# A change to a kernel

A Trainium2 kernel in Tile. Each change is traced through the code before it is run; then its result is given, and at the end why.

## The inputs

From the reference program:

~~~python
D_MODEL = 1024
BATCH = 1
SEQ = 512
DEPTH = 1
N_META = 16
BLOCK = 128
LEAD_PAD = BLOCK - N_META
SB_HEAD_DIM = 64
SB_WIDTH = D_MODEL // 2
SB_HEADS = SB_WIDTH // SB_HEAD_DIM
HG_HEAD_DIM = 128
HG_WIDTH = D_MODEL - SB_WIDTH
HG_HEADS = HG_WIDTH // HG_HEAD_DIM
MIX_WIDTH = SB_WIDTH + HG_WIDTH
IN_SPLITS = [SB_WIDTH, SB_WIDTH, SB_WIDTH, HG_WIDTH, HG_WIDTH, HG_WIDTH, HG_WIDTH]
IN_PROJ_WIDTH = sum(IN_SPLITS)
N_GROUPS = 4
EXPERTS_PER_GROUP = 8
N_EXPERTS = N_GROUPS * EXPERTS_PER_GROUP
TOP_K_IN_GROUP = 2
EXPERT_FF = D_MODEL // 2
MOE_BLOCK = 128
EPS = 1e-6
CHUNK = 64
CONV_CH = D_MODEL
CONV_K = 31
D_INNER = 2 * D_MODEL
HEAD_DIM = 64
N_HEADS = D_INNER // HEAD_DIM
N_GROUPS_2 = 8
HEADS_PER_GROUP = N_HEADS // N_GROUPS_2
D_STATE = 128
SSM_CONV_K = 4
XBC_CH = D_INNER + 2 * N_GROUPS_2 * D_STATE
FFN_HIDDEN = ((8 * D_MODEL // 3 + 255) // 256) * 256
RMS_EPS = 1e-6
LN_EPS = 1e-5
OFF_Z = 2 * CONV_CH
OFF_XBC = OFF_Z + D_INNER
OFF_DT = OFF_XBC + XBC_CH
def setup_inputs(seed=0):
    out = dict(first_inputs(seed))
    for name, value in second_inputs(seed + 1).items():
        if name != "x":
            out[name + "_2"] = value
    return out
def setup_inputs(seed=0):
    import zlib
    import numpy as np
    out = dict(_drawn_inputs(seed))
    spreads = {}
    factors = {'b_router_group': 2.891,
     'b_router_expert': 4.405,
     'gate_b_2': 8.0,
     'glu_b_2': 5.987,
     'conv_dw_b_2': 3.212,
     'conv_ln_b_2': 6.348,
     'conv_pw_b_2': 3.91,
     'ssm_conv_b_2': 2.851}
    for name, (base, spread) in spreads.items():
        noise = np.random.default_rng([zlib.crc32(name.encode()), seed]).standard_normal(out[name].shape)
        drawn = base * np.exp(spread * noise) if base else spread * noise
        out[name] = jnp.asarray(drawn.astype(out[name].dtype))
    for name, factor in factors.items():
        out[name] = (out[name] * factor).astype(out[name].dtype)
    return out
~~~

## The kernel

This version passes the check below. Parts that the changes do not touch are left out, as marked.

~~~python
from contextlib import ExitStack, contextmanager, nullcontext
import concourse.bass as bass
import concourse.tile as tile
from concourse import mybir
from concourse._compat import with_exitstack
F32 = mybir.dt.float32
F32R = mybir.dt.float32r
BF16 = mybir.dt.bfloat16
I32 = mybir.dt.int32
U8 = mybir.dt.uint8
AF = mybir.ActivationFunctionType
OP = mybir.AluOpType
# ... lines 13 to 15 left out
P = 128
D = 1024
T = 512
NT = 4
KD = 8
# ... lines 21 to 34 left out
    def tile(self, shape, dtype, name, tag, bufs=None):
        ps = self.pools[tag]
        i = self.n[tag] = self.n.get(tag, -1) + 1
        p = ps[i % len(ps)]
        return p.tile(shape, dtype, name=name, tag=tag, bufs=ps.count(p) if len(ps) > 1 else bufs)
# ... lines 40 to 93 left out
def gemm_feat(g, ws, xh, xl, evac):
    for c in range(2 * len(ws)):
        wh, wl = split(g, ws[c // 2][:, :, (c % 2) * P:(c % 2 + 1) * P], (KD, P))
        ps = g.psum.tile([P, 512], F32, name="psg", tag="t4", bufs=5)
        for k in range(KD):
            mm3(g.nc, ps, wh[:, k], wl[:, k], xh[:, k], xl[:, k], k == 0, k == KD - 1)
        evac(c, ps)
def to_feat(g, x, gain, xh, xl, xf=None):
    nc = g.nc
    for k in range(KD):
# ... lines 104 to 112 left out
def norm_chunk(g, pool, src, c, rows=P):
    nc = g.nc
    junk = pool.tile([P, D], F32, name="junk", tag="junk", bufs=1)
    ss = pool.tile([P, 1], F32, name="ss", tag="ss", bufs=4)
    nc.scalar.activation(junk[:rows], src, AF.Square, accum_out=ss[:rows])
# ... lines 118 to 133 left out
def gemm_krow(g, src, nk, rowlen, xget, out_feat, evac, banks, tail=0, first=0, more=None, steps=False, kx=3):
# ... lines 135 to 162 left out
    for k0 in order:
        kt = min(kc, nk - k0)
        w = load_w(g, src, k0 * P, kt, rowlen, 0, 1024)
        for kk in range(kt):
# ... lines 167 to 170 left out
            xs = xsplit(k, pool or g.kx, more[1] if pool else kx)
# ... lines 172 to 197 left out
def gemm_tok4(g, ws, xh, xl, evac):
    ps = [g.psum.tile([P, 512], F32, name="pst4", tag="t4", bufs=5) for _ in range(NT)]
    for i in range(KD // 2):
        wh, wl = split(g, ws[i // 2][:, 2 * (i % 2):2 * (i % 2) + 2, :], (2, 512))
        for c in range(NT):
            cs = slice(c * P, (c + 1) * P)
            for kk in range(2):
                k = 2 * i + kk
                mm3(g.nc, ps[c], xh[:, k, cs], xl[:, k, cs], wh[:, kk], wl[:, kk], k == 0, k == KD - 1)
    for c in range(NT):
        evac(c, ps[c])
def phase1(g, I, dbg):
# ... lines 210 to 214 left out
    hpool = g.hst.enter_context(tc.tile_pool(name="hres", bufs=1, side="right"))
    x = hpool.tile([P, NT, D], F32, name="x")
    k_st = ExitStack()
    mixp = g.hst.enter_context(tc.tile_pool(name="mixp", bufs=1, side="right"))
    g.mixp = mixp
    mix = mixp.tile([P, 8, T], F32, name="mix", tag="mix")
    kp = k_st.enter_context(tc.tile_pool(name="p1k", bufs=1, side="right"))
    sbo = k_st.enter_context(tc.tile_pool(name="sbo", bufs=1, side="right"))
    xt_st = ExitStack()
    pa = xt_st.enter_context(tc.tile_pool(name="p1", bufs=1, side="right"))
    ps_st = ExitStack()
    psg = ps_st.enter_context(tc.tile_pool(name="ps1g", bufs=2, space=PSUM, side="right"))
    pst_st = ExitStack()
    g.psum = Tags(g=[psg], ho=[psg], t4=[pst_st.enter_context(tc.tile_pool(name="ps1", bufs=1, space=PSUM))])
    hg_st = ExitStack()
    hgo = hg_st.enter_context(tc.tile_pool(name="hgo", bufs=1))
    xh = pa.tile([P, KD, T], F32R, name="xh")
    xl = pa.tile([P, KD, T], F32R, name="xl")
    xmT = pa.tile([P, KD, 32], F32, name="xmT")
    g.split = xt_st.enter_context(tc.tile_pool(name="split", bufs=2, side="right"))
    pt = xt_st.enter_context(tc.tile_pool(name="ptmp", bufs=1, side="right"))
    lb_st = ExitStack()
    lbp = lb_st.enter_context(tc.tile_pool(name="lbp", bufs=1, side="right"))
# ... lines 238 to 240 left out
    pn = pn_st.enter_context(tc.tile_pool(name="p1n", bufs=1, side="right"))
# ... lines 242 to 244 left out
    raw0 = pn.tile([KD, P], F32, name="raw0")
    nc.scalar.dma_start(raw0, rows128(I["g_mix"], KD))
# ... lines 247 to 256 left out
    for n in range(2):
        ps = g.psum.tile([P, 4, P], F32, name="pgn", tag="g")
        for k in range(4):
            r = o_gmix + 4 * n + k
            nc.tensor.matmul(ps[:, k], g.ident[:KD, r:r + 1].to_broadcast([KD, P]), raw0, start=True, stop=True)
# ... lines 262 to 275 left out
    def w_cols(c0):
        return [load_w(g, w_in, 0, KD, WROW, c0 + 256 * r, 256) for r in range(2)]
# ... lines 278 to 287 left out
    V.scalar_tensor_tensor(xm, xm, rs[:NMETA], gm[:NMETA], op0=OP.mult, op1=OP.mult)
    V.memset(xmT, 0.0)
    ps = g.psum.tile([P, 512], F32, name="pst", tag="g")
    for k in range(KD):
        nc.tensor.transpose(ps[:, k * NMETA:(k + 1) * NMETA], xm[:, k * P:(k + 1) * P], g.ident[:NMETA, :NMETA])
    V.tensor_copy(xmT[:, :, :NMETA], ps[:, :KD * NMETA].rearrange("p (k m) -> p k m", k=KD))
    mx = pn.tile([P, 512], F32, name="lmx")
    V.tensor_tensor(mx, lg[:, 0], lg[:, 1], op=OP.max)
    for i in range(2):
        V.tensor_sub(lg[:, i], lg[:, i], mx)
    nc.scalar.activation(lg, lg, AF.Exp)
    V.tensor_add(mx, lg[:, 0], lg[:, 1])
    V.reciprocal(lb1, mx)
    V.tensor_mul(lb, lg[:, 0], lb1)
    V.tensor_scalar(lb1, lb, -1.0, 1.0, op0=OP.mult, op1=OP.add)
    more_consts(g)
    rel, triu, trisl = g.rel, g.triu, g.trisl
    def ctile(name, dt=F32, shape=(P, P)):
        return kp.tile(list(shape), dt, name=name)
    def blk_eq(m, b):
        nb = P // b
        nc.gpsimd.memset(m, 1.0)
        mv = m.rearrange("p (n b) -> p n b", b=b)
        nc.gpsimd.affine_select(out=mv, in_=mv, pattern=[[-b, nb], [0, b]], compare_op=OP.is_ge,
                                fill=0.0, base=0, channel_multiplier=1)
        nc.gpsimd.affine_select(out=mv, in_=mv, pattern=[[b, nb], [0, b]], compare_op=OP.is_ge,
                                fill=0.0, base=b - 1, channel_multiplier=-1)
    ntri = ctile("ntri")
    V.tensor_scalar(ntri, rel, 0.0, -1.0, op0=OP.is_le, op1=OP.mult)
    nones = ctile("nones")
    V.memset(nones, -1.0)
    b64 = ctile("b64")
    blk_eq(b64, 64)
    tmpm = pn.tile([P, P], F32, name="tmpm")
    ntri32 = ctile("ntri32")
    blk_eq(tmpm, 32)
    V.tensor_mul(ntri32, ntri, tmpm)
    nv = ntri32.rearrange("p (n b) -> p n b", b=32)
    nc.gpsimd.affine_select(out=nv, in_=nv, pattern=[[32, 4], [0, 32]], compare_op=OP.is_ge,
                            fill=0.0, base=15, channel_multiplier=-1)
    r4 = ctile("r4")
    V.tensor_scalar(r4, rel, 0.0, None, op0=OP.is_equal)
    for s in (-96, -64, -32, 32, 64, 96):
        V.scalar_tensor_tensor(r4, rel, float(s), r4, op0=OP.is_equal, op1=OP.add)
    masks = {}
    for b in (64, 32, 16, 8):
        m = pn.tile([P, P], F32, name="tmpm2", tag="tmpm2")
        nc.gpsimd.memset(m, 1.0)
        mv = m.rearrange("p (n h b) -> p n h b", h=2, b=b)
        nc.gpsimd.memset(mv[:, :, 0, :], 0.0)
        mo = mv[:, :, 1, :]
        nb = P // (2 * b)
        nc.gpsimd.affine_select(out=mo, in_=mo, pattern=[[-2 * b, nb], [0, b]], compare_op=OP.is_ge,
                                fill=0.0, base=0, channel_multiplier=1)
        nc.gpsimd.affine_select(out=mo, in_=mo, pattern=[[2 * b, nb], [0, b]], compare_op=OP.is_ge,
                                fill=0.0, base=b - 1, channel_multiplier=-1)
        mu = ctile(f"hmu{b}", mybir.dt.uint32)
        V.tensor_copy(mu, m)
        masks[b] = mu
    m = pn.tile([P, P], F32, name="tmpm2", tag="tmpm2")
    blk_eq(m, 8)
    V.tensor_mul(m, m, triu)
    mu = ctile("hmud", mybir.dt.uint32)
    V.tensor_copy(mu, m)
    masks[0] = mu
    zb = kp.tile([1, P], BF16, name="zb")
    V.memset(zb, 0.0)
    pn_st.close()
    def meta_tok(ws):
        ps = g.psum.tile([P, 512], F32, name="psm", tag="t4", bufs=5)
        for r in range(2):
            for i in range(4):
                nc.tensor.matmul(ps[32 * i:32 * i + 32, :], xmT[:, 4 * r + i, :], ws[r][:, i],
                                 start=(r == 0), stop=(r == 1), tile_position=(0, 32 * i))
        s = pt.tile([P, 512], F32, name="mpart", tag="pt")
        V.tensor_copy(s, ps)
        ps = g.psum.tile([P, 512], F32, name="psm", tag="t4", bufs=5)
        nc.tensor.matmul(ps, r4, s, start=True, stop=True)
        return ps
    logf = hgo.tile([P, NT, 512], F32, name="logf")
    kin = hgo.tile([P, NT, 512], F32, name="kin")
    ih = hgo.tile([P, NT, 512], F32, name="ih")
    lfm, kim, ihm = (hgo.tile([NMETA, 512], F32, name=n) for n in ("lfm", "kim", "ihm"))
    vm = sbo.tile([P, 512], F32, name="vm")
    qT = sbo.tile([P, 4, T], F32, name="qT")
    kmT = sbo.tile([P, 4, 32], F32, name="kmT")
    xf = x.rearrange("p c d -> p (c d)")
    vt = xf[:, :2048].rearrange("p (c n) -> p c n", c=NT)
    kT = xf[:, 2048:].rearrange("p (c n) -> p c n", c=4)
    def f_evac(c, ps, rows=P):
        lf = logf[:, c] if rows == P else lfm
        kk = kin[:, c] if rows == P else kim
        nc.scalar.activation(lf, ps[:rows], AF.Sigmoid)
        nc.scalar.activation(kk, ps[:rows], AF.Sigmoid, scale=-1.0)
        V.tensor_mul(lf, lf, lb1[:rows])
        V.tensor_add(lf, lf, lb[:rows])
        V.tensor_mul(kk, kk, lb1[:rows])
    def silu_to(i):
        def evac(c, ps):
            s = pt.tile([P, 512], F32, name="sig", tag="pt")
            nc.scalar.activation(s, ps, AF.Sigmoid)
            V.tensor_mul(mix[:, i + c], ps, s)
        return evac
    gemm_tok4(g, wf, xh, xl, f_evac)
    f_evac(0, meta_tok(wf), NMETA)
    gemm_feat(g, w_cols(1536), xh, xl, silu_to(4))
    gemm_feat(g, w_cols(3072), xh, xl, silu_to(0))
    lb_st.close()
    hw_ = xt_st.enter_context(tc.tile_pool(name="hgw", bufs=1, side="right"))
    def ht(tag, shape=(P, 512), bufs=1, dt=F32):
        return hw_.tile(list(shape), dt, name=tag, tag=tag, bufs=bufs)
    def head_norm(ps, sq, ones, scale, gain, idx):
        nc.scalar.activation(sq, ps, AF.Square)
        pm = g.psum.tile([P, 512], F32, name="psn", tag="g")
        nc.tensor.matmul(pm, ones, sq, start=True, stop=True)
        nc.scalar.activation(sq, pm, AF.Ln, bias=g.eps, scale=scale)
        nc.scalar.activation(sq, sq, AF.Exp, scale=-0.5)
        V.scalar_tensor_tensor(mix[:, idx], ps, gain, sq, op0=OP.mult, op1=OP.mult)
    def hg_heads(hh):
        H = []
        for h in hh:
            q = Ctx()
            q.hs, q.hq = slice(h * P, (h + 1) * P), mix[:, 4 + h]
            ps = g.psum.tile([P, 512], F32, name="psb", tag="g")
            for c in range(NT):
                nc.tensor.matmul(ps[:, c * P:(c + 1) * P], logf[:, c, q.hs], triu, start=True, stop=True)
            bc = q.bc = ht("bc", bufs=2)
            nc.scalar.activation(bc, ps, AF.Copy)
            ps = g.psum.tile([P, 512], F32, name="psk", tag="g")
            for c in range(NT):
                nc.tensor.transpose(ps[:, c * P:(c + 1) * P], kin[:, c, q.hs], g.ident)
            q.kt = ht("kt", bufs=2)
            V.tensor_copy(q.kt, ps)
            qb = q.qb = ht("qb", bufs=2)
            nc.scalar.activation(qb, bc, AF.Exp)
            q.eb = ht("eb", (P, NT), bufs=2)
            V.tensor_copy(q.eb, qb.rearrange("p (c t) -> p c t", c=NT)[:, :, P - 1])
            nc.gpsimd.tensor_tensor(qb, qb, q.hq, op=OP.mult)
            q.sc = ht("sc", (P, NT, P), bufs=2)
            nc.gpsimd.memset(q.sc, 0.0)
            H.append(q)
        def level(q, b, lh, rh):
            pl = g.psum.tile([P, NT, P], F32, name="psl", tag="g")
            for c in range(NT):
                nc.tensor.matmul(pl[:, c, :], lh[:, c * P:(c + 1) * P], rh[:, c * P:(c + 1) * P],
                                 start=True, stop=True)
            V.copy_predicated(q.sc, masks[b][:, None, :].to_broadcast([P, NT, P]), pl)
        for b in (64, 32, 16, 8):
            nb = T // (2 * b)
            for q in H:
                dif = ht("dif", bufs=3)
                U = ht("U", bufs=3)
                dv = dif.rearrange("p (n b) -> p n b", b=2 * b)
                uv = U.rearrange("p (n b) -> p n b", b=2 * b)
                bv = q.bc.rearrange("p (n b) -> p n b", b=2 * b)
                kv = q.kt.rearrange("p (n b) -> p n b", b=2 * b)
                qv = q.hq.rearrange("p (n b) -> p n b", b=2 * b)
                V.tensor_tensor(dv, bv, bv[:, :, b - 1:b].to_broadcast([P, nb, 2 * b]), op=OP.subtract)
                nc.scalar.activation(dif, dif, AF.Abs)
                nc.scalar.activation(dif, dif, AF.Exp, scale=-1.0)
                nc.gpsimd.tensor_tensor(uv[:, :, :b], dv[:, :, :b], kv[:, :, :b], op=OP.mult)
                V.tensor_tensor(uv[:, :, b:], dv[:, :, b:], qv[:, :, b:], op=OP.mult)
                level(q, b, U, U)
        for q in H:
            dif = ht("dif", bufs=3)
            U = ht("U", bufs=3)
            dv = dif.rearrange("p (n b) -> p n b", b=8)
            bv = q.bc.rearrange("p (n b) -> p n b", b=8)
            V.tensor_tensor(dv, bv, bv[:, :, 3:4].to_broadcast([P, T // 8, 8]), op=OP.subtract)
            V.tensor_scalar(dif, dif, 80.0, -80.0, op0=OP.min, op1=OP.max)
            nc.scalar.activation(U, dif, AF.Exp, scale=-1.0)
            nc.scalar.activation(dif, dif, AF.Exp)
            nc.gpsimd.tensor_tensor(U, U, q.kt, op=OP.mult)
            V.tensor_tensor(dif, dif, q.hq, op=OP.mult)
            level(q, 0, U, dif)
        for h, q in zip(hh, H):
            ps = g.psum.tile([P, 3, P], F32, name="pss", tag="g")
            for c in range(3):
                nc.tensor.matmul(ps[:, c], trisl, logf[:, c, q.hs], start=True, stop=True)
            kd = ht("kd", (P, 3, P))
            nc.scalar.activation(kd, ps, AF.Exp)
            nc.gpsimd.tensor_tensor(kd, kd, kin[:, :3, q.hs], op=OP.mult)
            pv = g.psum.tile([P, NT, P], F32, name="pkv", tag="g")
            nc.tensor.matmul(pv[:, 3, :], kim[:, q.hs], ihm[:, q.hs], start=True, stop=True)
            for c in range(3):
                nc.tensor.matmul(pv[:, c, :], kd[:, c], ih[:, c, q.hs], start=True, stop=True)
            S = ht("S", (P, NT, P))
            V.tensor_copy(S[:, 0], pv[:, 3])
            for c in range(3):
                V.scalar_tensor_tensor(S[:, c + 1], S[:, c], q.eb[:, c:c + 1], pv[:, c], op0=OP.mult, op1=OP.add)
            o = g.psum.tile([P, 512], F32, name="oh", tag="ho", bufs=1)
            for c in range(NT):
                cs = slice(c * P, (c + 1) * P)
                nc.tensor.matmul(o[:, cs], ih[:, c, q.hs], q.sc[:, c], start=True, stop=False)
                nc.tensor.matmul(o[:, cs], S[:, c], q.qb[:, cs], start=False, stop=True)
            head_norm(o, ht("sq"), g.ones, 1.0 / P, vec[:, o_hg + h:o_hg + h + 1], 4 + h)
            nc.gpsimd.tensor_tensor(mix[:, 4 + h], mix[:, 4 + h], mix[:, h], op=OP.mult)
    def v_proj():
        w = w_rows(1024)
        gemm_tok4(g, w, xh, xl, lambda c, ps: V.tensor_copy(vt[:, c], ps))
        V.tensor_copy(vm, meta_tok(w))
    def k_proj():
        w = w_cols(512)
        gemm_feat(g, w, xh, xl, lambda c, ps: V.tensor_copy(kT[:, c], ps))
        ps = g.psum.tile([P, 4, 32], F32, name="psm", tag="t4", bufs=5)
        for c in range(4):
            for k in range(KD):
                nc.tensor.matmul(ps[:, c], w[c // 2][:, k, (c % 2) * P:(c % 2 + 1) * P], xmT[:, k],
                                 start=(k == 0), stop=(k == KD - 1))
        V.tensor_copy(kmT, ps)
    def q_proj():
        gemm_feat(g, w_cols(0), xh, xl, lambda c, ps: nc.scalar.activation(qT[:, c], ps, AF.Copy, scale=0.125))
    def softplus(z, out, tmp):
        nc.scalar.activation(tmp, z, AF.Abs)
        nc.scalar.activation(tmp, tmp, AF.Exp, scale=-1.0)
        nc.scalar.activation(tmp, tmp, AF.Ln, bias=1.0)
        V.scalar_tensor_tensor(out, z, 0.0, tmp, op0=OP.max, op1=OP.add)
    def sb_pair(hp):
        run = runs = None
        def parts(name, x, n):
            if n < 256:
                return (x,)
            pool = sp_ if name == "s" else sq_
            hi = pool.tile([P, 2, 512], F32R, name=name + "h", bufs=2)
            lo = pool.tile([P, 2, 512], F32R, name=name + "l", bufs=2)
            V.tensor_copy(hi[:, :, :n], x[:, :, :n])
            (V if name == "s" else nc.gpsimd).tensor_tensor(lo[:, :, :n], x[:, :, :n], hi[:, :, :n], op=OP.subtract)
            return hi, lo
        def minus(zz, name, xs, a, n, last):
            ms = {("tri", 1): ntri, ("tri", 2): ntr, ("ones", 1): nones, ("ones", 2): nor}
            for i, x in enumerate(xs):
                nc.tensor.matmul(zz, ms[name, len(xs)], x[:, a, :n], start=False,
                                 stop=(last and i == len(xs) - 1), skip_group_check=True)
        o = g.psum.tile([P, 512], F32, name="o", tag="o", bufs=1)
        for j in (3, 2, 1, 0):
            N = T - P * j
            z = g.psum.tile([P, 2, 512], F32, name="z", tag="z", bufs=3)
            for a in range(2):
                nc.tensor.matmul(z[:, a, :N], kT[64 * a:64 * a + 64, hp, P * j:P * j + P],
                                 qT[64 * a:64 * a + 64, hp, P * j:], start=True, stop=False,
                                 skip_group_check=True)
            if j == 3:
                nc.tensor.matmul(o, zb, zb[:, 0:1].to_broadcast([1, 512]), start=True, stop=False, skip_group_check=True)
            tmp = sp_.tile([P, 2, 512], F32, name="sbt", tag="sbt", bufs=2)
            spt = sp_.tile([P, 2, 512], F32, name="spt", tag="spt", bufs=4)
            softplus(z[:, :, :N], spt[:, :, :N], tmp[:, :, :N])
            dg = spt[:, :, :P]
            nc.gpsimd.affine_select(out=dg, in_=dg, pattern=[[0, 2], [1, P]], compare_op=OP.is_gt,
                                    fill=0.0, base=0, channel_multiplier=-1)
            sums = parts("s", spt, N)
            for a in range(2):
                minus(z[:, a, :N], "tri", sums, a, N, run is None)
                if run is not None:
                    minus(z[:, a, P:N], "ones", runs, a, N - P, True)
            wt = sq_.tile([P, 2, 512], F32, name="wt", tag="wt", bufs=2)
            nc.scalar.activation(wt[:, :, :N], z[:, :, :N], AF.Exp)
            dg = wt[:, :, :P]
            nc.gpsimd.affine_select(out=dg, in_=dg, pattern=[[0, 2], [1, P]], compare_op=OP.is_gt,
                                    fill=0.0, base=0, channel_multiplier=-1)
            if run is not None:
                nc.gpsimd.tensor_tensor(spt[:, :, P:N], spt[:, :, P:N], run[:, :, :N - P], op=OP.add)
            run, runs = spt, (sums if run is None else parts("r", spt, N))
            for a in range(2):
                h = 2 * hp + a
                nc.tensor.matmul(o[64 * a:64 * a + 64, P * j:], vt[:, j, 64 * h:64 * h + 64], wt[:, a, :N],
                                 start=False, stop=False, skip_group_check=True, tile_position=(0, 64 * a))
        zm = g.psum.tile([P, 512], F32, name="zm", tag="g")
        for a in range(2):
            nc.tensor.matmul(zm[32 * a:32 * a + 32, :], kmT[64 * a:64 * a + 64, hp, :],
                             qT[64 * a:64 * a + 64, hp, :], start=True, stop=False, skip_group_check=True,
                             tile_position=(64 * a, 32 * a))
        tmp, spm, wm = (sq_.tile([P, 512], F32, name=n) for n in ("mt", "spm", "wm"))
        softplus(zm[:64], spm[:64], tmp[:64])
        nc.tensor.matmul(zm[:64], ntri32[:64, :64], spm[:64], start=False, stop=False, skip_group_check=True)
        for a in range(2):
            for i, r in enumerate(runs):
                nc.tensor.matmul(zm[:64], nom[:, 32 - 32 * a:96 - 32 * a], r[:, a, :], start=False,
                                 stop=(a + i == 2), skip_group_check=True)
        nc.scalar.activation(wm[:64], zm[:64], AF.Exp)
        for a in range(2):
            h = 2 * hp + a
            nc.tensor.matmul(o[64 * a:64 * a + 64, :], vm[32 * a:32 * a + 32, 64 * h:64 * h + 64],
                             wm[32 * a:32 * a + 32, :], start=False, stop=True, skip_group_check=True,
                             tile_position=(32 * a, 64 * a))
        head_norm(o, sq_.tile([P, 512], F32, name="sq", bufs=2) if hp < 3 else kT[:, 3], b64, 1.0 / 64,
                  vec[:, o_sb + hp:o_sb + hp + 1], hp)
    pre = nc.scalar.preload_act_table_set("natural_log_exp_and_others")
    tc.keep_in_program_order(pre)
    with tc.issue_after(pre.ins):
        w = w_rows(2560)
        gemm_tok4(g, w, xh, xl, lambda c, ps: V.tensor_copy(ih[:, c], ps))
        V.tensor_copy(ihm, meta_tok(w)[:NMETA])
        nc.scalar.activation(logf, logf, AF.Ln)
        nc.scalar.activation(lfm, lfm, AF.Ln)
        ps = g.psum.tile([P, 512], F32, name="pss", tag="g")
        nc.tensor.matmul(ps[:NMETA], trisl[:NMETA, :NMETA], lfm, start=True, stop=True)
        nc.scalar.activation(lfm, ps[:NMETA], AF.Exp)
        nc.gpsimd.tensor_tensor(kim, kim, lfm, op=OP.mult)
        hg_heads((0, 1))
        k_proj()
        hg_heads((2, 3))
        q_proj()
        v_proj()
        xt_st.close()
        pst_st.close()
        a_st, b_st = ExitStack(), ExitStack()
        sp_ = b_st.enter_context(tc.tile_pool(name="sb", bufs=1, side="right"))
        ntr, nor = (sp_.tile([P, P], F32R, name=n) for n in ("ntr", "nor"))
        V.tensor_copy(ntr, ntri)
        V.tensor_copy(nor, nones)
        nom = sp_.tile([P, 96], F32R, name="nom")
        V.tensor_scalar(nom, nones[:, :96], 0.0, None, op0=OP.mult)
        V.tensor_copy(nom[:, 32:64], nones[:, :32])
        sq_ = b_st.enter_context(tc.tile_pool(name="sb2", bufs=1, side="right"))
        psz = a_st.enter_context(tc.tile_pool(name="ps1z", bufs=1, space=PSUM))
        ps_st.close()
        hg_st.close()
        pso = a_st.enter_context(tc.tile_pool(name="ps1o", bufs=1, space=PSUM, side="right"))
        g.psum = Tags(z=[psz, psz, pso], g=[psz], o=[pso])
        route_consts(g, I)
        p3_loads(g, I, kp)
        for hp in range(4):
            sb_pair(hp)
            if hp == 0:
                p3_params(g, g.psum)
        b_st.close()
        k_st.close()
    if dbg is not None and "o_sbT" in dbg:
        for i in range(4):
            nc.sync.dma_start(dbg["o_sbT"][i * P:(i + 1) * P, :], mix[:, i])
            nc.sync.dma_start(dbg["o_hgT"][i * P:(i + 1) * P, :], mix[:, 4 + i])
    h = x
    g.rb = ExitStack()
    ringb = g.rb.enter_context(tc.tile_pool(name="ringb", bufs=NB))
    g.rp = g.rb.enter_context(tc.tile_pool(name="route", bufs=1))
    rt = route_tiles(g)
    mn_st = g.mn_st = ExitStack()
    mnp = mn_st.enter_context(tc.tile_pool(name="mnp", bufs=1))
    mnl = g.mnl = mnp.tile([P, NT, D], F32R, name="mnl")
    g.mnh = None
    w_st = ExitStack()
    g.split = w_st.enter_context(tc.tile_pool(name="split1", bufs=4, side="right"))
    g.kx = w_st.enter_context(tc.tile_pool(name="kx0", bufs=1, side="right"))
    got = {}
    def loads():
        for c in range(NT):
            nc.scalar.dma_start(x[:, c], dap(x_ap, c * P * D, [[D, P], [1, D]]))
        g.wr = g.kx.tile([P, KD, 36], F32, name="wr")
        nc.scalar.dma_start(g.wr[:, :, 0:4], dap(I["w_router_group"], 0, [[4, P], [4 * P, KD], [1, 4]]))
        nc.scalar.dma_start(g.wr[:, :, 4:36], dap(I["w_router_expert"], 0, [[32, P], [32 * P, KD], [1, 32]]))
        V.tensor_tensor(g.wr, g.wr, g.gcol[:, :, None].to_broadcast([P, KD, 36]), op=OP.mult)
    def evac(i, ps):
        got["ps", i] = ps
        if i == 0:
            loads()
        if i >= 6:
            yield from chunk(i // 2, (i % 2,), (ps,))
        elif i % 2:
            yield from chunk(i // 2, (0, 1), (got["ps", i - 1], ps))
    def chunk(c, ns, banks):
        if 0 in ns:
            got["ss"] = g.kx.tile([P, 4], F32, name="ss", tag="ss", bufs=4)
            got["pl"] = banks[0]
        ss, bank = got["ss"], got["pl"]
        pl = bank[:, :36]
        hT = {}
        for n, ps in zip(ns, banks):
            hv = h[:, c, 512 * n:512 * n + 512]
            V.tensor_add(hv, hv, ps)
        yield
        for n, ps in zip(ns, banks):
            for k in range(4):
                kk = 4 * n + k
                nc.tensor.transpose(ps[:, k * P:(k + 1) * P], h[:, c, kk * P:(kk + 1) * P], g.ident)
        for n, ps in zip(ns, banks):
            hT[n] = g.kx.tile([P, 4, P], F32, name="hT", bufs=3)
            V.tensor_copy(hT[n], ps.rearrange("p (k t) -> p k t", k=4))
            junk = g.kx.tile([P, 512], BF16, name="junk")
            nc.scalar.activation(junk, h[:, c, 512 * n:512 * n + 512], AF.Square, accum_out=ss[:, n:n + 1])
        if 1 in ns:
            rs = g.rsn[:, c:c + 1]
            V.tensor_add(ss[:, 2:3], ss[:, 0:1], ss[:, 1:2])
            nc.scalar.activation(ss[:, 3:4], ss[:, 2:3], AF.Ln, bias=g.eps, scale=1.0 / D)
            nc.scalar.activation(rs, ss[:, 3:4], AF.Exp, scale=-0.5)
        yield
        for n in ns:
            for k in range(4):
                nc.tensor.matmul(pl, hT[n][:, k], g.wr[:, 4 * n + k], start=(n + k == 0), stop=(n == 1 and k == 3))
        if 1 not in ns:
            return
        if 1 in ns:
            V.scalar_tensor_tensor(g.L[:, c], pl, rs, g.br, op0=OP.mult, op1=OP.add)
            if g.mnh is None:
                g.mnh = mixp.tile([P, NT, D], F32R, name="mnh", tag="mix")
            mnh = g.mnh
            nc.scalar.activation(mnh[:, c], h[:, c], AF.Copy, scale=rs)
            for n in range(2):
                v = slice(512 * n, 512 * n + 512)
                t = g.kx.tile([P, 512], F32, name="mnt")
                nc.scalar.activation(t, h[:, c, v], AF.Copy, scale=rs)
                nc.gpsimd.tensor_tensor(mnl[:, c, v], t, mnh[:, c, v], op=OP.subtract)
        choose(g, rt, c)
        if c == 0:
            yield
            yield
            yield
            places(g, rt, 0, bank)
        got[c] = bank
        if c < NT - 1:
            return
        got["pz"] = [g.psum.tile([P, 2, 2, 2 * P], F32, name="pz", tag="z", bufs=3) for _ in range(2)]
        for d in range(NT):
            if d < NT - 1:
                places(g, rt, d + 1, got[d + 1])
            first_rows(d)
    def first_rows(c):
        for k in range(KD):
            ks = slice(k * P, (k + 1) * P)
            px = got["pz"][k // 4][:, k // 2 % 2, k % 2]
            nc.tensor.matmul(px, g.mnh[:, c, ks], rt.oh[c], start=(c == 0 and k % 2 == 0), stop=False,
                             skip_group_check=True)
            nc.tensor.matmul(px, mnl[:, c, ks], rt.oh[c], start=False, stop=(c == NT - 1 and k % 2 == 1),
                             skip_group_check=True)
    gemm_krow(g, I["w_out"], KD, D, lambda k: mix[:, k], False, evac, ("2z", "2z", "2z", "g", "o"),
              tail=3, first=4, steps=True, kx=4)
    fullest(g, rt, got["pl"])
    g.pz = got["pz"]
    w_st.close()
    g.a_st, g.rt = a_st, rt
    g.wi, g.ringb = 0, ringb
    if dbg is not None and "h1" in dbg:
        for c in range(NT):
            nc.sync.dma_start(dbg["h1"][c * P:(c + 1) * P, :], h[:, c])
    return h
def route_consts(g, I):
    nc, V = g.nc, g.nc.vector
    mc = g.const
    def iota_row(name, n, base=0, step=1):
        t = mc.tile([P, n], F32, name=name)
        nc.gpsimd.iota(t, pattern=[[step, n]], base=base, channel_multiplier=0, allow_small_or_imprecise_dtypes=True)
        return t
    g.ios = iota_row("ios", 2 * P)
    g.io32 = iota_row("io32", 32)
    g.io4 = g.io32[:, 0:4]
    g.iog = mc.tile([P, NE], F32, name="iog")
    nc.gpsimd.iota(g.iog, pattern=[[1, 4], [0, 8]], base=0, channel_multiplier=0,
                   allow_small_or_imprecise_dtypes=True)
    g.pbase = iota_row("pbase", NE // 4, 0, 2 * P)
    g.trib = mc.tile([P, P], BF16, name="trib")
    V.tensor_scalar(g.trib, g.rel, 0.0, None, op0=OP.is_gt)
    g.oneb = mc.tile([P, P], BF16, name="oneb")
    V.memset(g.oneb, 1.0)
    g.rsn = mc.tile([P, NT], F32, name="rsn")
    g.L = mc.tile([P, NT, 36], F32, name="L")
    g.br = mc.tile([P, 36], F32, name="br")
    nc.scalar.dma_start(g.br[:, 0:4], dap(I["b_router_group"], 0, [[0, P], [1, 4]]))
    nc.scalar.dma_start(g.br[:, 4:36], dap(I["b_router_expert"], 0, [[0, P], [1, 32]]))
    g.gcol = g.vec1[:, g.o_gffn:g.o_gffn + KD]
def route_tiles(g):
    rp, rt = g.rp, Ctx()
    def small(name, *shape):
        return rp.tile([P] + list(shape), F32, name=name)
    rt.small = small
    rt.gm, rt.gi, rt.v = small("gm", NT), small("gi", NT), small("v", 2, NT)
    rt.eid, rt.pos = small("eid", 2, NT), small("pos", 2, NT)
    rt.O = small("O", 2, NT, NE)
    rt.far = small("far", 2, NT)
    rt.srel = small("srel", 2, NT, NE // 4)
    rt.M = [rp.tile([P, NE], BF16, name=f"M{c}") for c in range(NT)]
    rt.oh = [None] * NT
    return rt
def slots(g, rt, d, cs):
    V = g.nc.vector
    for c in cs:
        at = rt.srel[:, :, c, d] if d else rt.far[:, :, c]
        rt.oh[c] = g.rp.tile([P, 2 * P], F32R, name=f"oh{c}", tag=f"oh{c}")
        t = g.rp.tile([P, 2 * P], F32, name="ot_", tag=f"ot{c % 2}")
        V.tensor_scalar(t, g.ios, at[:, 0:1], None, op0=OP.is_equal)
        V.scalar_tensor_tensor(rt.oh[c], g.ios, at[:, 1:2], t, op0=OP.is_equal, op1=OP.add)
def choose(g, rt, c):
    V = g.nc.vector
    gl, el = g.L[:, c, 0:4], g.L[:, c, 4:36]
    cc = slice(c, c + 1)
    vk = g.kx.tile([P, 2, NE], F32, name="vk", tag="vk", bufs=4)
    k4 = g.kx.tile([P, 4], F32, name="k4", tag="k4", bufs=4)
# ... lines 773 to 787 left out
def places(g, rt, c, bank):
# ... lines 789 to 793 left out
    posj = g.kx.tile([P, 2, NE], F32, name="posj", tag="vk", bufs=4)
    V.tensor_tensor(posj, rt.O[:, :, c], pr[:, None, :].to_broadcast([P, 2, NE]), op=OP.mult)
    V.tensor_reduce(rt.pos[:, :, c], posj, axis=AX.X, op=OP.add)
    ok = g.kx.tile([P, 2], F32, name="ok", tag="k4", bufs=4)
# ... lines 798 to 813 left out
def moe(g, I, h, dbg):
# ... lines 815 to 817 left out
    g.ringc = st.enter_context(tc.tile_pool(name="ringc", bufs=NC, side="right"))
# ... lines 819 to 842 left out
    wk = wk_st.enter_context(tc.tile_pool(name="moew", bufs=1, side="right"))
# ... lines 844 to 846 left out
    for k in range(KD):
# ... lines 848 to 873 left out
    with tc.If(cnt > CAP):
# ... lines 875 to 887 left out
        with tc.For_i(0, NE, 1) as e:
# ... lines 889 to 893 left out
            for f in range(4):
                fs = slice(f * P, (f + 1) * P)
                w1 = wk.tile([P, KD, P], F32, name="ow1", tag="yh")
                w2 = wk.tile([P, KD, P], F32, name="ow2", tag="yl")
# ... lines 898 to 935 left out
    def sums(c, n, ps, ohT, yh, yl):
# ... lines 937 to 940 left out
        nc.gpsimd.tensor_tensor(hp[:, c, ns], tt[:, c, ns], gpr[:, ns], op=OP.mult)
# ... lines 942 to 989 left out
    for p in range(NE // 2):
# ... lines 991 to 993 left out
        if p % 2 == 0:
            og2 = onehots(p // 2)
            xg = gather() if p else xg0
            if p == NE // 2 - 2:
                mn_st.close()
                hp = tt_st.enter_context(tc.tile_pool(name="hpp", bufs=1, side="right")).tile(
                    [P, NT, D], F32, name="hp")
# ... lines 1001 to 1013 left out
        for j in range(2):
            ps = pp.tile([P, FF], F32, name=f"pgu{j}", tag=f"gu{j}")
            for k in range(KD):
                for i in range(2):
                    nc.tensor.matmul(ps[64 * i:64 * i + 64], xg[k // 4][:, k % 4, q0 + 64 * i:q0 + 64 * i + 64],
                                     ws[4 * j + 2 * (k // 4) + i][:, k % 4],
                                     start=(k == 0), stop=(k == KD - 1), tile_position=(0, 64 * i))
# ... lines 1021 to 1044 left out
            ps = pp.tile([P, 512], F32, name="py", tag="y", bufs=2)
# ... lines 1046 to 1065 left out
    xh = p3.xh = xpool.tile([P, KD, T], F32R, name="xh3")
    xl = p3.xl = xpool.tile([P, KD, T], F32R, name="xl3")
    r1s = []
    for c in range(NT):
# ... lines 1070 to 1079 left out
        for i in range(2):
            ps = pp.tile([P, 4, P], F32, name="pst", tag=("g", "y")[i], bufs=2)
            for k in range(4):
                nc.tensor.matmul(ps[:, k], hp[:, c, (4 * i + k) * P:(4 * i + k + 1) * P], dg, start=True, stop=True)
# ... lines 1084 to 1142 left out
def phase3(g, I, h, out, dbg):
# ... lines 1144 to 1153 left out
    g.psum = pp = ps_st.enter_context(tc.tile_pool(name="ps3", bufs=2, space=PSUM))
# ... lines 1155 to 1163 left out
    def load_cols(src, rowlen, cols):
        w = ring_tile(g)
        n = sum(c for _, c in cols)
        v = w[:, :KD * n].rearrange("p (k n) -> p k n", k=KD)
        o = 0
        for c0, cn in cols:
            nc.sync.dma_start(v[:, :, o:o + cn], dap(src, c0, [[rowlen, P], [P * rowlen, KD], [1, cn]]))
            o += cn
        return v
    def proj(w, c, tag="g", m=P):
        hi = g.split.tile([P, 1024], F32R, name="hi", tag="hi")
        lo = g.split.tile([P, 1024], F32R, name="lo", tag="lo")
        wh = hi[:, :KD * m].rearrange("p (k n) -> p k n", k=KD)
        wl = lo[:, :KD * m].rearrange("p (k n) -> p k n", k=KD)
# ... lines 1178 to 1181 left out
        for k in range(KD):
            mm3(nc, ps[:m], wh[:, k], wl[:, k], xh[:, k], xl[:, k], k == 0, k == KD - 1)
# ... lines 1184 to 1188 left out
    lnp = ln_st.enter_context(tc.tile_pool(name="lnp", bufs=1, side="right"))
    gw_st = ExitStack()
    wk = gw_st.enter_context(tc.tile_pool(name="gw", bufs=2, side="right"))
# ... lines 1192 to 1404 left out
    hp2 = h_st.enter_context(tc.tile_pool(name="hres2", bufs=1, side="right"))
    h = hp2.tile([P, NT, D], F32, name="h3")
    m_st = ExitStack()
    kp_ = m_st.enter_context(tc.tile_pool(name="kx", bufs=2, side="right"))
    g.kx = kp_
    mix = kp_.tile([P, 8, T], F32, name="mix", bufs=1)
    kt_st = ExitStack()
    ktp = kt_st.enter_context(tc.tile_pool(name="kt", bufs=2, side="right"))
# ... lines 1413 to 1451 left out
    more = mk_st.enter_context(tc.tile_pool(name="mk", bufs=2, side="right"))
    np_st = ExitStack()
    np_ = np_st.enter_context(tc.tile_pool(name="nrm4", bufs=1))
# ... lines 1455 to 1465 left out
    def add_normed(pool, gain, i, ps, scale, done):
# ... lines 1467 to 1472 left out
        junk = pool.tile([P, 512], F32, name="junk", tag="junk", bufs=1)
        nc.scalar.activation(junk, ps, AF.Square, scale=scale, accum_out=ss[:, n:n + 1])
# ... lines 1475 to 1483 left out
    def mo_done(c, n):
# ... lines 1485 to 1489 left out
        junk = np_.tile([P, 512], F32, name="junk", tag="junk", bufs=1)
        nc.scalar.activation(junk, h[:, c, ns], AF.Square, accum_out=s4[:, n:n + 1])
# ... lines 1492 to 1512 left out
    fp = f_st.enter_context(tc.tile_pool(name="ffn", bufs=1, side="right"))
# ... lines 1514 to 1520 left out
    fo = f_st.enter_context(tc.tile_pool(name="fo", bufs=1, side="right"))
    g.kx = f_st.enter_context(tc.tile_pool(name="kx2", bufs=2, side="right"))
# ... lines 1523 to 1584 left out
~~~

## The check

Each version is built for the chip and then run in the instruction-level simulator with its race detector on. The run must end, and the outputs must be finite and agree with the reference within bounds. A version can fail by a data race, a semaphore race, a deadlock, NaN or inf, wrong values, a read of memory that it has not written, or a refusal by the build. The simulator fills memory that was never written with NaN and refuses most reads of bytes that still belong to an earlier tile. Tile gives a tile its slot at its first write; tiles of one tag take their slots in the order in which the code first writes them, while other ready work may be reordered; a deadlock over slots is found when the kernel is built.

## Change 1, to the kernel above

~~~diff
--- before.py
+++ after.py
@@ -526,7 +526,7 @@
                 nc.tensor.matmul(z[:, a, :N], kT[64 * a:64 * a + 64, hp, P * j:P * j + P],
                                  qT[64 * a:64 * a + 64, hp, P * j:], start=True, stop=False,
                                  skip_group_check=True)
-            if j == 3:
+            if j == 2:
                 nc.tensor.matmul(o, zb, zb[:, 0:1].to_broadcast([1, 512]), start=True, stop=False, skip_group_check=True)
             tmp = sp_.tile([P, 2, 512], F32, name="sbt", tag="sbt", bufs=2)
             spt = sp_.tile([P, 2, 512], F32, name="spt", tag="spt", bufs=4)
@@ -608,7 +608,7 @@
         p3_loads(g, I, kp)
         for hp in range(4):
             sb_pair(hp)
-            if hp == 0:
+            if hp == 1:
                 p3_params(g, g.psum)
         b_st.close()
         k_st.close()
~~~

### Trace

1. Hunk 1, in `sb_pair`: the guard on `nc.tensor.matmul(o, zb, zb[:, 0:1].to_broadcast([1, 512]), start=True, ...)` goes from `j == 3` to `j == 2`. It touches the `o` tile (tag `o`, `bufs=1`, pool `pso`, one 2 KiB bank) and its written-bits. Hunk 2, in `phase1`: `p3_params(g, g.psum)` moves from after `sb_pair(0)` to after `sb_pair(1)`. It touches whatever tags `p3_params` uses in `g.psum`, and constants in left-out lines.

2. Role of the moved matmul. `zb` is `[1, P]` BF16 from `V.memset(zb, 0.0)`. The contraction has K=1, the output is 128 x 512 and every product is 0. With `start=True` it clears the bits of the bank over all four quadrants, writes 0.0 in all 512 columns and sets their bits. The Trainium skill, page "PSUM — Partial Sum Buffer", says that a `first_mm` matmul overwrites, and that later ones without it add where the bit is set.

3. Operands are unchanged and remain legal: SBUF sources of one dtype, PSUM output of 512 fp32 columns, one bank. `zb` is still written in `kp` long before its read, and `kp` closes only at `k_st.close()`.

4. First trip, j=3: N = 512 - 384 = 128. `z[:, a, :128]` starts with its own `start=True`, so z is sound. No zero matmul is issued. `wt[:, :, :128]` is formed, then for a=0,1 `nc.tensor.matmul(o[64 * a:64 * a + 64, P * j:], vt[:, j, ...], wt[:, a, :N], start=False, ...)` writes o columns 384..511 on partitions 0..63 and 64..127. This is now the first write of `o`, with no start before it.

5. What does that first write land on? For hp=0 the bank came from `ps1g` (closed by `ps_st.close()`), last used by tag `g` or `ho` tiles; which one depends on allocation not printed. For hp=1 the single `o` slot holds hp=0's finished sums with all bits set, so the product is added to the old head's values in columns 384..511. The old contents are finite attention sums. Whether the simulator treats this accumulation as a refused read of an earlier tile's bytes is not shown by the printed lines.

6. Middle trip, j=2: N=256. The z matmuls run, then the zero matmul with `start=True` hits the whole of `o`. It is later in program order than the j=3 products, and the TensorE page says MATMULs start and complete in program order. So columns 384..511 are overwritten with 0.0. The whole block-3 keys term, `vt[:, 3]` times the diagonal weights, is gone. Then j=2 adds to columns 256..511.

7. Last trips: j=1 adds to 128..511, j=0 adds to 0..511, and the meta tokens add with `start=False, stop=True`. Columns 0..383 are complete. Columns 384..511 lack only the j=3 term.

8. Is the loss recovered anywhere? `run` and `runs` carry softplus sums only and correct the z weights; they never re-add values to `o`. `head_norm(o, ...)` squares, averages over the head and rescales the reduced sum. A missing nearest-key term changes direction as well as size, so normalization does not hide it. The loss recurs for hp 0..3, so every stick-breaking head is wrong for tokens 385..511, about a quarter of the sequence. `w_out` then carries it into `h` and the router.

9. Can it become NaN in the output? The stale sum of step 5 is erased by the overwrite at j=2 before `AF.Square` reads `o`. The scales and `g.eps` are unchanged, so results stay finite.

10. Race or deadlock from the move? Both sides of the swap are TensorE writes to the same tile at full-array or column-tiled positions. The zero matmul has K=1 at row position 0, and the products use `tile_position=(0, 64 * a)`, also row 0, so no different row tiles meet here. No slot is requested anew: `o` takes its slot at j=3 after the preceding `head_norm` finished with it, and those reads do not wait on this `o`.

11. Hunk 2: `sb_pair(0)` ran before `p3_params` in the passing code, so its reads do not depend on it. `vec` columns `o_sb + hp` are loaded in earlier, left-out lines. `p3_params` is left out; `g.psum` with tags z, g, o is alive after hp=1 and `a_st` is not closed there, and `kp` is open too. Its printed consumers come after the loop. Nothing printed makes the later call fail.

12. Weighing: the certain fault is the erased j=3 contribution, on every schedule. The accumulation onto the previous tile's bytes is met earlier in time, but a refusal there depends on how the simulator counts an accumulating write. The forecast is finite output with wrong values; a stale-read refusal is the runner-up.

Verdict before the run: it gives wrong values (chance of passing: 3 in 100).

### Result

The version read memory that it had not written, or went out of bounds.

~~~text
RuntimeError: Attempt to read data for psum tensor o_1892 (id: 93) accessed memory that's potentially conflicting with
  - psn_1552 (line 39, id: 82)
~~~

## Why change 1 failed

Another version passed the same check. Against the failing version (the hunks that bear on the fault; 5 others are left out):

~~~diff
--- before.py
+++ after.py
@@ -526,7 +526,7 @@
                 nc.tensor.matmul(z[:, a, :N], kT[64 * a:64 * a + 64, hp, P * j:P * j + P],
                                  qT[64 * a:64 * a + 64, hp, P * j:], start=True, stop=False,
                                  skip_group_check=True)
-            if j == 2:
+            if j == 3:
                 nc.tensor.matmul(o, zb, zb[:, 0:1].to_broadcast([1, 512]), start=True, stop=False, skip_group_check=True)
             tmp = sp_.tile([P, 2, 512], F32, name="sbt", tag="sbt", bufs=2)
             spt = sp_.tile([P, 2, 512], F32, name="spt", tag="spt", bufs=4)
~~~

The guard `if j == 2:` delays the zero matmul `nc.tensor.matmul(o, zb, ..., start=True, ...)` past the first trip. At j=3, N = 128, and the first access to `o` becomes the product into `o[64 * a:64 * a + 64, P * j:]` with `start=False`. The Trainium skill, page "PSUM — Partial Sum Buffer", says such a matmul adds where the written-bit is set, so it reads old data. `pso` is opened on the right after `ps_st.close()` frees `ps1g`, whose tag `g` held the `psn` tiles of the earlier `head_norm` calls. The bytes still belong to `psn_1552`, and the read is refused. The message names both tiles but not the instruction; the j=3 product of hp=0 is the likely reader, since later `psn` tiles come from `psz`.

The deciding rule is the check's: most reads of bytes that still belong to an earlier tile are refused. The message applies it, and the skill page makes the product a read.

The hunk shown from the passing version restores `j == 3`, so the zero matmul again precedes every accumulation. That is a cure. A chip would be harmed: by the same page the late `start=True` overwrites columns 384 to 511 and erases the j=3 products, whatever was stale.

The trace in hindsight. Step 5 reached the refused access, then dropped it: "Whether the simulator treats this accumulation as a refused read of an earlier tile's bytes is not shown by the printed lines." The stated check refuses most reads of bytes of an earlier tile, step 2 had already quoted that later matmuls add where bits are set, and `ps_st.close()` before `pso` shows whose bytes they were. Step 12 repeats the doubt and puts the j=2 erasure first, although the j=3 access comes one trip earlier and also occurs on every schedule.

Step 5 also speaks of old "finite attention sums"; that fits hp=1, while at hp=0 the bank holds contents left from `ps1g`, such as a `psn` tile.

The second fault, the erasure in steps 6 to 8, is sound by the skill page, but no run got far enough to show it. The passing version lacks it, since its zero matmul comes first. The recounted widths (128, 256; columns 384 to 511) hold.

To carry over. When the `start=True` matmul that opens a PSUM tile moves to a later trip, find the tile's new first access: where the written-bits are set, a `start=False` product there reads the bank's previous tile, and this is met before any wrong value reaches an output.
